# A change to a kernel

A Trainium2 kernel in raw Bass. Each change is traced through the code before it is run; then its result is given, and at the end why.

## The inputs

From the reference program:

~~~python
D_MODEL = 1024
BATCH = 1
SEQ = 1024
DEPTH = 1
DEC_BATCH = 8
DEC_SEQ = 8
PAST_LEN = 8192
PAGE_SIZE = 128
D_MIX = D_MODEL
GLA_WIDTH = D_MIX // 2
RG_WIDTH = D_MIX - GLA_WIDTH
N_GLA_HEADS = 4
GLA_DV = GLA_WIDTH // N_GLA_HEADS
GLA_DK = GLA_DV // 2
GLA_QK = N_GLA_HEADS * GLA_DK
GATE_RANK = 16
GATE_TAU = 16.0
GLA_CHUNK = 64
RG_BLOCKS = 8
RG_BLOCK_W = RG_WIDTH // RG_BLOCKS
RG_C = 8.0
CONV_W = 4
D_FF = -(-8 * D_MODEL // (3 * 256)) * 256
DN_ALPHA = (2.0 * DEPTH) ** 0.25
DN_BETA = (8.0 * DEPTH) ** -0.25
LN_EPS = 1e-5
RMS_EPS = 1e-6
IN_SIZES = (GLA_QK, GLA_QK, GLA_WIDTH, GLA_WIDTH, GATE_RANK, RG_WIDTH, RG_WIDTH)
D_IN = sum(IN_SIZES)
IN_SPLITS = tuple(int(s) for s in np.cumsum(IN_SIZES)[:-1])
kernel_name = "hymba_gla_rglru_deepnorm_step"
~~~

The reference program's inputs, by name, type and shape:

~~~text
x_prompt: float32 [1, 1024, 1024]
x_sample: float32 [8, 8, 1024]
state_gla: float32 [1, 8, 4, 64, 128]
state_rglru: float32 [1, 8, 512]
state_conv: float32 [1, 8, 3, 512]
w_in: float32 [1, 1024, 2576]
gla_w_gate: float32 [1, 16, 256]
gla_b_gate: float32 [1, 256]
gla_norm_g: float32 [1, 128]
rg_conv_w: float32 [1, 4, 512]
rg_conv_b: float32 [1, 512]
rg_w_a: float32 [1, 8, 64, 64]
rg_b_a: float32 [1, 512]
rg_w_x: float32 [1, 8, 64, 64]
rg_b_x: float32 [1, 512]
rg_lambda: float32 [1, 512]
w_out: float32 [1, 1024, 1024]
ln1_g: float32 [1, 1024]
ln1_b: float32 [1, 1024]
ffn_w_gate: float32 [1, 1024, 2816]
ffn_w_up: float32 [1, 1024, 2816]
ffn_w_down: float32 [1, 2816, 1024]
ln2_g: float32 [1, 1024]
ln2_b: float32 [1, 1024]
~~~

## The kernel

This version passes the check below. Parts that the changes do not touch are left out, as marked.

~~~python
from contextlib import ExitStack
import concourse.bass as bass
from concourse import mybir
F32 = mybir.dt.float32
F32R = mybir.dt.float32r
ACT = mybir.ActivationFunctionType
ALU = mybir.AluOpType
P = 128
D = 1024
KC = D // P
TP = 1024
NB, LS = 8, 8
TS = NB * LS
T = TP + TS
NT = -(-T // P)
CH = [(0, 364), (364, 362), (726, 362)]
CW = CH[0][1]
F = 2816
NF = F // P
NG = NF // 2
DK, DV, CHUNK = 64, 128, 64
STEPS = TP // P
RANK = 16
COL_Q, COL_G, COL_Z, COL_XR, COL_GR = 0, 1024, 1536, 1552, 2064
ALPHA = 2.0 ** 0.25
LN_EPS, RMS_EPS = 1e-5, 1e-6
N_Z, N_XR, N_QKV, N_GR, N_G, N_WO, N_FFN = 0, 1, 5, 13, 17, 21, 29
def tokens(i):
    return i * P, min(P, T - i * P)
def chunk_of(i):
    t0, w = tokens(i)
    return max(k for k, (c0, _) in enumerate(CH) if c0 < t0 + w)
def tiles_of(k):
    return -(-T // P) if k == 2 else (CH[k][0] + CH[k][1]) // P
def tiles_for(k):
    return -(-(CH[k][0] + CH[k][1]) // P)
WO_EARLY = 6
Z_AFTER = (3, 6, NT - 1)
def out_bank(n):
    return n % 8 if n < NT else (0, 1, 2, 7)[(n - NT) % 4]
class Steps:
    def __init__(self, eng, sem):
        self.eng, self.sem, self.base, self.k = eng, sem, 0, 0
    def __call__(self, ins):
        ins.then_inc(self.sem, 1)
        self.k += 1
        self.eng.wait_ge(self.sem, self.base + self.k)
    def enter(self, i, per):
        self.saved, self.per = self.base + self.k, per
        self.base, self.k = i * per + self.saved, 0
    def leave(self, n):
        assert self.k == self.per, (self.k, self.per)
        self.base, self.k = self.saved + n * self.per, 0
def build(nc, x_prompt, x_sample, state_gla, state_rglru, state_conv, w_in, gla_w_gate, gla_b_gate,
          gla_norm_g, rg_conv_w, rg_conv_b, rg_w_a, rg_b_a, rg_w_x, rg_b_x, rg_lambda, w_out,
          ln1_g, ln1_b, ffn_w_gate, ffn_w_up, ffn_w_down, ln2_g, ln2_b,
          y_prompt, y_sample, gla_p, rg_p, conv_p, gla_s, rg_s, conv_s):
    ctx = ExitStack()
    with ctx:
        def at(name, shape, offset, dt=F32):
            return nc.alloc_sbuf_tensor_at(name, shape, dt, offset=BASE + offset)
        def sem(name):
            return ctx.enter_context(nc.semaphore(name))
        BASE = 16512
        TB = T * 4
        R_HIGH, R_LOW = 0, 8 * TB
        R_OHS = 16 * TB
        R_X = R_OHS + NT * 4096
        R_G = R_X + 32768
        R_RING = R_G + 45056
        R_RAW = R_RING + 4 * TB
        R_CONST = R_RAW + 8192
        act_h = at("act_h", [P, KC, T], R_HIGH, F32R)
        act_l = at("act_l", [P, KC, T], R_LOW, F32R)
        qk = at("qk", [P, 4, T], R_OHS)
        xr = at("xr", [P, 4, T], R_OHS + 4 * TB)
        rows = at("rows", [P, NT, D], R_OHS)
        v = at("v", [P, 4, T], R_X)
        soft = at("soft", [P, 2, T], R_X)
        z = at("z", [RANK, T], R_X + 2 * TB)
        cum = at("cum", [P, 2, T], R_X + 4 * TB)
        m01 = at("m01", [P, T], R_X + 6 * TB)
        gw = at("gw", [P, 2, P], R_X + 7 * TB)
        x_in = at("x_in", [P, NT, D], R_G)
        xc, t1, t2, tn = (at(n, [P, T], R_G + j * TB) for j, n in enumerate(("xc", "t1", "t2", "tn")))
        gw4 = at("gw4", [P, 4, 2, P], R_G + 4 * TB)
        g_at = [R_G]
        def gla(name, shape, bufs=1):
            size = 4
            for s in shape[1:]:
                size *= s
            out = []
            for b in range(bufs):
                out.append(at(f"{name}{b}", shape, g_at[0]))
                g_at[0] += -(-size // 32) * 32
            return out
        eb, enb, een = gla("eb", [P, 2, P])[0], gla("enb", [P, 2, P])[0], gla("een", [P, 2, P])[0]
        qe = gla("qe", [P, 2, 2, P], 2)
        qi = gla("qi", [P, 2, 2, CHUNK], 2)
        ke = gla("ke", [P, 2, P], 2)
        ka = gla("ka", [P, 2, CHUNK], 2)
        k2 = gla("k2", [P, 2, P], 2)
        k2t = gla("k2t", [P, 2 * P], 2)
        vt = gla("vt", [P, 4 * DV], 2)
        sc = gla("sc", [P, 4, P], 2)
        s_p = gla("s_p", [P, 2, DV])[0]
        s_s = gla("s_s", [P, 2, NB, DV])[0]
        vb = [*gla("vb", [P, NB, DV]),
              at("vb1", [P, NB, DV], R_X + 6 * TB)]
        gx = gla("gx", [P, CW], 2)
        gt = gla("gt", [P, CW], 2)
        assert g_at[0] <= R_RING
        sq = at("sq", [P, T], R_X + 8192)
        sg = [at(f"sg{b}", [P, CW], R_X + 8192 + TB + b * 1472) for b in range(2)]
        rs = at("rs", [P, T], R_X + 24576)
        wh = [at(f"wh{b}", [P, KC, P], R_RING + b * 8192, F32R) for b in range(2)]
        wl = [at(f"wl{b}", [P, KC, P], R_RING + b * 8192 + 4096, F32R) for b in range(2)]
        raw = [at(f"raw{b}", [P, 1024], R_RAW + b * 4096) for b in range(2)]
        wo_h = [at(f"wo_h{b}", [P, KC, 512], r, F32R) for b, r in enumerate((R_G, R_X))]
        wo_l = [at(f"wo_l{b}", [P, KC, 512], r + 16384, F32R) for b, r in enumerate((R_G, R_X))]
        ln1 = at("ln1", [P, 2, D], R_G + 32768)
        gu_h = [[at(f"gu_h{m}{b}", [P, KC, P], R_G + m * 16384 + b * 8192, F32R) for b in range(2)] for m in range(2)]
        gu_l = [[at(f"gu_l{m}{b}", [P, KC, P], R_G + m * 16384 + b * 8192 + 4096, F32R) for b in range(2)]
                for m in range(2)]
        wd_h = [at(f"wd_h{b}", [P, D], R_X + b * 8192, F32R) for b in range(2)]
        wd_l = [at(f"wd_l{b}", [P, D], R_X + b * 8192 + 4096, F32R) for b in range(2)]
        ln2 = at("ln2", [P, 2, D], R_X + 16384)
        sl = [at(f"sl{b}", [P, CW], R_X + 24576 + b * 1472) for b in range(2)]
        hf = [at(f"hf{b}", [P, CW], R_X + 24576 + (2 + b) * 1472) for b in range(2)]
        hid_h = [at(f"hid_h{b}", [P, T], R_RING + b * TB, F32R) for b in range(2)]
        hid_l = [at(f"hid_l{b}", [P, T], R_RING + (2 + b) * TB, F32R) for b in range(2)]
        c_at = [R_CONST]
        def const(name, shape):
            size = 4
            for s in shape[1:]:
                size *= s
            out = at(name, shape, c_at[0])
            c_at[0] += -(-size // 32) * 32
            return out
        ident = const("ident", [P, P])
        causal = const("causal", [P, P])
        smask = const("smask", [TS, TS])
        ones = const("ones", [P, P])
        bmask = const("bmask", [TS, NB])
        par = const("par", [P, 35])
        cw = par[:, 0:16].rearrange("p (j c) -> p j c", j=4)
        cb, ba, bx, lam = (par[:, 16 + 4 * j:20 + 4 * j] for j in range(4))
        bg, gn = par[:, 32:34], par[:, 34:35]
        pk = const("pk", [P, 4, 4])
        hba, hbx, kp, kn = (pk[:, :, j] for j in range(4))
        cur = const("cur", [P, 4])
        e0, e1, e2, e3 = (const(n, [P, 4]) for n in ("e0", "e1", "e2", "e3"))
        eps = const("eps", [P, 1])
        res = const("res", [P, NG])
        dec = [const(f"dec{b}", [P, 2, NB]) for b in range(2)]
        dec2 = const("dec2", [P, 2])
        stats = [const(f"stats{b}", [P, 2, 6]) for b in range(2)]
        mv = [const(f"mv{b}", [P, 4]) for b in range(2)]
        wgate = at("wgate", [RANK, 2, P], R_X + 7 * TB + 1024)
        assert c_at[0] <= 229344 - BASE, c_at[0] - (229344 - BASE)
        st_in = at("st_in", [P, 4, 32], R_OHS + 8 * TB)
        st_out = at("st_out", [P, 4, 36], R_OHS + 8 * TB + 512)
        st_rows = at("st_rows", [36, 512], R_X)
        par_rows = at("par_rows", [35, P], R_X + 2048)
        ps = [ctx.enter_context(nc.psum_tensor(f"ps{b}", [P, 512], F32)) for b in range(8)]
        x_loaded = [sem(f"x_loaded{i}") for i in range(NT)]
        raw_loaded = [sem("raw_loaded0"), sem("raw_loaded1")]
        params_loaded, gw_loaded, state_loaded = sem("params_loaded"), sem("gw_loaded"), sem("state_loaded")
        gla_state_loaded, ln1_loaded, ln2_loaded = sem("gla_state_loaded"), sem("ln1_loaded"), sem("ln2_loaded")
        out_stored, states_stored = sem("out_stored"), sem("states_stored")
        ident_made, consts_made, gw_zeroed = sem("ident_made"), sem("consts_made"), sem("gw_zeroed")
        turned, turned_high, turned_low = sem("turned"), sem("turned_high"), sem("turned_low")
        w_high, w_low = sem("w_high"), sem("w_low")
        in_done, in_read = sem("in_done"), sem("in_read")
        zg_done, zg_read, soft_ready, cum_ready = sem("zg_done"), sem("zg_read"), sem("soft_ready"), sem("cum_ready")
        states_turned, states_read = sem("states_turned"), sem("states_read")
        states_back, states_rows = sem("states_back"), sem("states_rows")
        dve_step, act_step, pool_step = sem("dve_step"), sem("act_step"), sem("pool_step")
        lam_abs, lam_ready = sem("lam_abs"), sem("lam_ready")
        conv_ready, gates_done, gates_read = sem("conv_ready"), sem("gates_done"), sem("gates_read")
        decay_ready, room_ready, root_ready, h_ready = sem("decay_ready"), sem("room_ready"), sem("root_ready"), sem("h_ready")
        d_ready, exp_ready, prep_ready = sem("d_ready"), sem("exp_ready"), sem("prep_ready")
        a_done, b_done, tok_ready, sc_ready, o_ready = (sem(n) for n in ("a_done", "b_done", "tok_ready", "sc_ready", "o_ready"))
        vb_ready, kv_done, kv_read = sem("vb_ready"), sem("kv_done"), sem("kv_read")
        gx_ready, poly_ready, tanh_ready, gelu_done = (sem(n) for n in ("gx_ready", "poly_ready", "tanh_ready", "gelu_done"))
        sq_ready, ms_done, rs_ready, o_normed, sg_ready, yg_ready = (
            sem(n) for n in ("sq_ready", "ms_done", "rs_ready", "o_normed", "sg_ready", "yg_ready"))
        y_high, yr_high, y_low, y_low2 = sem("y_high"), sem("yr_high"), sem("y_low"), sem("y_low2")
        op_done, op_read = sem("op_done"), sem("op_read")
        var_ready, std_ready, ln_z, ln_done = sem("var_ready"), sem("std_ready"), sem("ln_z"), sem("ln_done")
        gate_done, up_done, silu_ready, hid_ready, hid_high, hid_low = (
            sem(n) for n in ("gate_done", "up_done", "silu_ready", "hid_ready", "hid_high", "hid_low"))
        down_done, down_read = sem("down_done"), sem("down_read")
        w_in_v = w_in.rearrange("l (c p) n -> p (l c) n", p=P)
        w_out_v = w_out.rearrange("l (c p) n -> p (l c) n", p=P)
        w_gu_v = [w.rearrange("l (c p) n -> p (l c) n", p=P) for w in (ffn_w_gate, ffn_w_up)]
        w_dn_v = ffn_w_down.rearrange("l f n -> (l f) n")
        xp_v = x_prompt.rearrange("b t d -> (b t) d")
        xs_v = x_sample.rearrange("b t d -> (b t) d")
        yp_v = y_prompt.rearrange("b t d -> (b t) d")
        ys_v = y_sample.rearrange("b t d -> (b t) d")
        def raw3(n, c=KC):
            return raw[n % 2][:, :].rearrange("p (c n) -> p c n", c=c)
        block = ctx.enter_context(nc.Block())
        @block.sync
        def _(sp):
            def x_rows(i):
                return xp_v[i * P:(i + 1) * P, :] if i < NT - 1 else xs_v
            def piece(n, slot, src, dst=None):
                if not isinstance(n, int) or n >= 2:
                    sp.wait_ge(w_low, n - 1)
                sp.dma_start(raw3(slot) if dst is None else dst, src).then_inc(raw_loaded[slot % 2], 16)
            def w_in_tile(col):
                return w_in_v[:, :, bass.ds(col, P)]
            sp.dma_start(x_in[:, 0, :], x_rows(0)).then_inc(x_loaded[0], 16)
            piece(0, 0, w_in_v[:, :, COL_Z:COL_Z + RANK], raw[0][:, 0:KC * RANK].rearrange("p (c n) -> p c n", c=KC))
            for i in range(1, 4):
                sp.dma_start(x_in[:, i, :], x_rows(i)).then_inc(x_loaded[i], 16)
            piece(1, 1, w_in_tile(COL_XR))
            for i in range(4, NT):
                w = tokens(i)[1]
                sp.dma_start(x_in[0:w, i, :], x_rows(i)).then_inc(x_loaded[i], 16)
            for n in range(2, 5):
                piece(n, n, w_in_tile(COL_XR + (n - 1) * P))
            sp.wait_ge(gw_zeroed, 1)
            for c in range(4):
                for m, w in enumerate((rg_w_a, rg_w_x)):
                    for q in range(2):
                        sp.dma_start(gw4[q * 64:q * 64 + 64, c, m, q * 64:q * 64 + 64],
                                     w[0, 2 * c + q]).then_inc(gw_loaded, 16)
            for p in range(2):
                sp.dma_start(s_s[:, p, :, :], state_gla[0, :, 2 * p:2 * p + 2].rearrange("b q d v -> (q d) b v")
# ... lines 233 to 247 left out
            sp.wait_ge(kv_read, STEPS + 2)
            sp.dma_start(gla_p[0, 0].rearrange("(p q) d v -> (q d) p v", q=2), s_p[:, :, :]).then_inc(states_stored, 16)
            for p in range(2):
                sp.dma_start(gla_s[0, :, 2 * p:2 * p + 2].rearrange("b q d v -> (q d) b v"),
# ... lines 252 to 263 left out
            def ffn_pieces(g):
                for j in range(2):
                    for m in range(2):
                        k = 3 * j + m
                        piece(g * 6 + (N_FFN + k), N_FFN + k, w_gu_v[m][:, :, bass.ds(g * 256 + j * P, P)])
                    k = 3 * j + 2
                    piece(g * 6 + (N_FFN + k), N_FFN + k, w_dn_v[bass.ds(g * 256 + j * P, P), :],
                          raw[(N_FFN + k) % 2][:, :])
# ... lines 272 to 284 left out
        def _(pool):
# ... lines 286 to 310 left out
            step(pool.memset(m01[:, :], 1.0))
            pool.memset(m01[:, 0:TP:CHUNK], 0.0)
            pool.memset(m01[:, TP:T:LS], 0.0)
            step(pool.memset(res[:, :], 1.0))
            step(pool.memset(res[:, 0:1], ALPHA))
            pool.memset(dec2[:, :], 0.0).then_inc(consts_made, 1)
            def low(n, slot, dst, src):
                pool.wait_ge(w_high, n + 1)
                pool.tensor_tensor(dst[0], src, dst[1].bitcast(F32), ALU.subtract).then_inc(w_low, 1)
            def ring_low(n, slot):
                low(n, slot, (wl[slot % 2][:, :, :], wh[slot % 2][:, :, :]), raw3(slot))
# ... lines 322 to 326 left out
            def gelu_poly(m):
                w = CH[m % 3][1]
                pool.wait_ge(gx_ready, m + 1)
                if m >= 2:
                    pool.wait_ge(gelu_done, m - 1)
                a, b = gx[m % 2][:, 0:w], gt[m % 2][:, 0:w]
                step(pool.tensor_tensor(b, a, a, ALU.mult))
                step(pool.tensor_scalar(b, b, 0.044715, 1.0, ALU.mult, ALU.add))
                pool.tensor_tensor(b, b, a, ALU.mult).then_inc(poly_ready, 1)
# ... lines 336 to 342 left out
            def wo_low(m):
                q, b = m % 4, m // 4
                low(N_WO + m, N_WO + m, (wo_l[b][:, 2 * q:2 * q + 2, :], wo_h[b][:, 2 * q:2 * q + 2, :]),
                    raw3(N_WO + m, 2))
# ... lines 347 to 355 left out
            def affine(i, ln, base):
                w = tokens(i)[1]
                pool.wait_ge(ln_z, base + i + 1)
                pool.tensor_tensor(rows[0:w, i, :], rows[0:w, i, :], ln[0:w, 1, :], ALU.add).then_inc(ln_done, 1)
# ... lines 360 to 362 left out
            def ffn_lows(g):
                for j in range(2):
                    for m in range(2):
                        k = 3 * j + m
                        low(g * 6 + (N_FFN + k), N_FFN + k, (gu_l[m][j][:, :, :], gu_h[m][j][:, :, :]), raw3(N_FFN + k))
                    k = 3 * j + 2
                    low(g * 6 + (N_FFN + k), N_FFN + k, (wd_l[j][:, :], wd_h[j][:, :]), raw[(N_FFN + k) % 2][:, :])
# ... lines 370 to 375 left out
        def _(act):
            step = Steps(act, act_step)
            def turn_high(n):
                i, g = n // 2, n % 2
                t0, w = tokens(i % NT)
                act.wait_ge(turned, n + 1)
                act.activation(act_h[:, 4 * g:4 * g + 4, t0:t0 + w],
                               ps[3 + n % 4][:, :].rearrange("p (c t) -> p c t", c=4)[:, :, 0:w],
                               ACT.Copy).then_inc(turned_high, 1)
            def high(n, slot, dst, src, uses):
                act.wait_ge(raw_loaded[slot % 2], uses)
                act.activation(dst, src, ACT.Copy).then_inc(w_high, 1)
            def loads(n, slot):
                return (n - slot % 2) * 8 + 16
            def ring_high(n, slot, wait=True):
                if wait:
                    act.wait_ge(in_done, n * 3 - 3)
                high(n, slot, wh[slot % 2][:, :, :], raw3(slot), loads(n, slot))
            def read(n, k, out, fn=ACT.Copy, also=None):
                c0, cn = CH[k]
                act.wait_ge(in_done, n * 3 + (k + 1))
                ins = act.activation(out, ps[k][:, 0:cn], fn)
                ins.then_inc(in_read, 1)
                return ins
# ... lines 400 to 426 left out
            def rg_tanh(i, k):
                c0, cn = CH[k]
                if k == 0:
                    act.wait_ge(h_ready, i + 1)
                act.wait_ge(gates_done, i * 3 + (k + 1))
                act.activation(t1[:, c0:c0 + cn], ps[3][:, 0:cn], ACT.Tanh, bias=cur[:, 0:1], scale=0.5)
                act.activation(t2[:, c0:c0 + cn], ps[4][:, 0:cn], ACT.Tanh, bias=cur[:, 1:2],
                               scale=0.5).then_inc(gates_read, 1)
# ... lines 435 to 437 left out
                def tile(j, k):
                    c0, cn = CH[k]
                    read(n + j, k, dst[:, bass.ds(i * 2 + j, 1), c0:c0 + cn])
# ... lines 441 to 462 left out
            def exps(s):
                w = tokens(s)[1]
                t0 = tokens(s)[0]
                act.wait_ge(d_ready, s + 1)
                act.activation(een[:, :, 0:w], een[:, :, 0:w], ACT.Exp, scale=1 / 16)
                act.activation(enb[:, :, 0:w], cum[:, :, t0:t0 + w], ACT.Exp, scale=-1 / 16)
                act.activation(eb[:, :, 0:w], cum[:, :, t0:t0 + w], ACT.Exp, scale=1 / 16).then_inc(exp_ready, 1)
            def to_tokens(s):
                w = tokens(s)[1]
                act.wait_ge(a_done, s + 1)
                act.activation(k2t[s % 2][0:w, :], ps[4][0:w, 0:2 * P], ACT.Copy)
                act.activation(vt[s % 2][0:w, :], ps[5][0:w, :], ACT.Copy).then_inc(tok_ready, 1)
            def gelu_tanh(m):
                w = CH[m % 3][1]
                act.wait_ge(poly_ready, m + 1)
                act.activation(gt[m % 2][:, 0:w], gt[m % 2][:, 0:w], ACT.Tanh,
                               scale=0.7978845608028654).then_inc(tanh_ready, 1)
            exps(0)
            for m in range(12):
# ... lines 482 to 486 left out
                act.wait_ge(in_done, n * 3 + k + 1)
                act.activation(gx[m % 2][:, 0:CH[k][1]], ps[k][:, 0:CH[k][1]], ACT.Copy).then_inc(gx_ready, 1)
                if k == 2:
                    ring_high(n + 2, n + 2)
# ... lines 491 to 494 left out
                if m == STEPS + 1:
                    act.wait_ge(states_back, 1)
                    act.activation(st_rows[:, :], ps[4][0:36, :], ACT.Copy).then_inc(states_rows, 1)
                if m == STEPS + 2:
                    act.wait_ge(o_ready, STEPS + 1)
                    act.activation(sq[:, :], qk[:, 0, :], ACT.Square).then_inc(sq_ready, 1)
            gelu_tanh(11)
            def wo_high(m):
                q, b = m % 4, m // 4
                n = N_WO + m
                high(n, n, wo_h[b][:, 2 * q:2 * q + 2, :], raw3(n, 2), loads(n, n))
            for h in range(4):
                n = N_G + h
                if h:
                    act.wait_ge(o_normed, h)
                for k, (c0, cn) in enumerate(CH):
                    act.wait_ge(ms_done, 3 * h + k + 1)
                    ins = act.activation(rs[:, c0:c0 + cn], ps[3 + k][:, 0:cn], ACT.Ln, bias=eps[:, 0:1])
                step(ins)
                act.activation(rs[:, :], rs[:, :], ACT.Exp, scale=-0.5).then_inc(rs_ready, 1)
                if h < 3:
                    act.activation(sq[:, :], qk[:, h + 1, :], ACT.Square).then_inc(sq_ready, 1)
                if h == 2:
                    act.wait_ge(states_stored, 16 * 7)
                if h == 3:
                    act.wait_ge(gelu_done, 12)
                if h >= 2:
                    for m in range(4 * (h - 2), min(4 * (h - 2) + 4, WO_EARLY)):
                        wo_high(m)
                for k, (c0, cn) in enumerate(CH):
                    u = 3 * h + k
                    if u >= 2:
                        act.wait_ge(yg_ready, u - 1)
                    act.wait_ge(in_done, n * 3 + k + 1)
                    act.activation(sg[u % 2][:, 0:cn], ps[k][:, 0:cn], ACT.Silu).then_inc(sg_ready, 1)
                    if h == 3:
                        new = range(tiles_of(k - 1) if k else 0, tiles_of(k))
                        for i in new:
                            t0, w = tokens(i)
                            act.activation(act_h[:, 4:8, t0:t0 + w], xr[:, :, t0:t0 + w], ACT.Copy).then_inc(yr_high, 1)
                        act.wait_ge(yg_ready, u + 1)
                        for i in new:
                            t0, w = tokens(i)
                            act.activation(act_h[:, 0:4, t0:t0 + w], qk[:, :, t0:t0 + w], ACT.Copy).then_inc(y_high, 1)
                if h < 2:
                    ring_high(n + 2, n + 2)
            for m in range(WO_EARLY, 8):
                wo_high(m)
            def root(i, base):
                w = tokens(i)[1]
                act.wait_ge(var_ready, base + i + 1)
                act.activation(mv[i % 2][0:w, 1:2], mv[i % 2][0:w, 1:2], ACT.Sqrt).then_inc(std_ready, 1)
            def ffn_highs(g, j):
                for m in range(2):
                    k = 3 * j + m
                    n = g * 6 + (N_FFN + k)
                    high(n, N_FFN + k, gu_h[m][j][:, :, :], raw3(N_FFN + k), loads(n, N_FFN + k))
                return 3 * j + 2
            def down_high(g, j):
                k = 3 * j + 2
                n = g * 6 + (N_FFN + k)
                high(n, N_FFN + k, wd_h[j][:, :], raw[(N_FFN + k) % 2][:, :], loads(n, N_FFN + k))
            act.wait_ge(op_done, NT)
            for i in range(NT):
                root(i, 0)
                if i == 5:
                    ffn_highs(0, 0)
                if i >= 1:
                    for n in (2 * (i - 1), 2 * (i - 1) + 1):
                        turn_high(2 * NT + n)
            for n in (2 * NT - 2, 2 * NT - 1):
                turn_high(2 * NT + n)
            act.wait_ge(op_done, 2 * NT)
            down_high(0, 0)
            ffn_highs(0, 1)
            down_high(0, 1)
            def unit(g, u):
                j, k = u // 3, u % 3
                c0, cn = CH[k]
                act.wait_ge(gate_done, g * 6 + (u + 1))
                act.activation(sl[u % 2][:, 0:cn], ps[u % 2][:, 0:cn], ACT.Silu).then_inc(silu_ready, 1)
            def unit_high(g, u):
                j, k = u // 3, u % 3
                c0, cn = CH[k]
                act.wait_ge(hid_ready, g * 6 + (u + 1))
                act.activation(hid_h[j][:, c0:c0 + cn], hf[u % 2][:, 0:cn], ACT.Copy).then_inc(hid_high, 1)
            def ffn(g, more):
                for u in range(6):
                    unit(g, u)
                    if u:
                        unit_high(g, u - 1)
                    if more and u == 3:
                        act.wait_ge(up_done, g * 6 + 3)
                        ffn_highs(g + 1, 0)
                unit_high(g, 5)
                if more:
                    act.wait_ge(down_done, g * (2 * NT) + 2 * NT)
                    down_high(g + 1, 0)
                    act.wait_ge(up_done, g * 6 + 6)
                    ffn_highs(g + 1, 1)
                    down_high(g + 1, 1)
            with act.Fori(0, NG - 1) as g:
                ffn(g, True)
            ffn(NG - 1, False)
            for i in range(NT):
                root(i, NT)
        @block.vector
        def _(dve):
            step = Steps(dve, dve_step)
            def turn_low(n):
                i, g = n // 2, n % 2
                t0, w = tokens(i % NT)
                dve.wait_ge(turned_high, n + 1)
                dve.tensor_tensor(act_l[:, 4 * g:4 * g + 4, t0:t0 + w],
                                  ps[3 + n % 4][:, :].rearrange("p (c t) -> p c t", c=4)[:, :, 0:w],
                                  act_h[:, 4 * g:4 * g + 4, t0:t0 + w].bitcast(F32),
                                  ALU.subtract).then_inc(turned_low, 1)
            for n in range(2 * NT):
                turn_low(n)
            dve.memset(gw4[:, :, :, :], 0.0).then_inc(gw_zeroed, 1)
            dve.wait_ge(states_turned, 1)
            dve.tensor_copy(par[:, :], ps[7][:, P:P + 35])
            dve.tensor_copy(st_in[:, :, :], ps[7][:, 0:128].rearrange("p (c n) -> p c n", c=4)).then_inc(states_read, 1)
            dve.wait_ge(lam_ready, 1)
            step(dve.tensor_scalar(e1[:, :], e0[:, :], 2.0, None, ALU.add))
            step(dve.reciprocal(e1[:, :], e1[:, :]))
            step(dve.tensor_tensor(e1[:, :], e0[:, :], e1[:, :], ALU.mult))
            step(dve.tensor_tensor(e2[:, :], e1[:, :], e1[:, :], ALU.mult))
            step(dve.tensor_scalar(e3[:, :], e2[:, :], 1 / 17, None, ALU.mult))
            for q in range(15, 1, -2):
                step(dve.scalar_tensor_tensor(out=e3[:, :], in0=e3[:, :], scalar=1.0 / q, in1=e2[:, :],
                                              op0=ALU.add, op1=ALU.mult))
            step(dve.scalar_tensor_tensor(out=e3[:, :], in0=e3[:, :], scalar=1.0, in1=e1[:, :],
                                          op0=ALU.add, op1=ALU.mult))
            step(dve.tensor_scalar(e2[:, :], lam[:, :], -1.0, 0.0, ALU.mult, ALU.max))
            step(dve.scalar_tensor_tensor(out=e3[:, :], in0=e3[:, :], scalar=2.0, in1=e2[:, :],
                                          op0=ALU.mult, op1=ALU.add))
            dve.tensor_scalar(kp, e3[:, :], 2.0, None, ALU.mult)
            dve.tensor_scalar(kn, e3[:, :], -4.0, None, ALU.mult).then_inc(h_ready, 1)
            dve.tensor_scalar(hba, ba[:, :], 0.5, None, ALU.mult)
            step(dve.tensor_scalar(hbx, bx[:, :], 0.5, None, ALU.mult))
            dve.wait_ge(soft_ready, 1)
            dve.wait_ge(consts_made, 1)
            step(dve.scalar_tensor_tensor(out=cum[:, :, :], in0=cum[:, :, :], scalar=0.0, in1=soft[:, :, :],
                                          op0=ALU.min, op1=ALU.subtract))
            for p in range(2):
                ins = dve.tensor_tensor_scan(cum[:, p, :], m01[:, :], cum[:, p, :], 0.0, ALU.mult, ALU.add)
            ins.then_inc(cum_ready, 1)
            dve.wait_ge(in_read, 3 * N_QKV)
            dve.wait_ge(gw_loaded, 16 * 16)
            def sample(tile, a, b):
                return tile.rearrange("p (b t) -> p b t", b=NB)[:, :, a:b]
            def rg_conv(ch, k):
                one = bass.ds(ch, 1)
                x_t = xr[:, one, :].rearrange("p o t -> p (o t)")
                c0, c1 = CH[k][0], CH[k][0] + CH[k][1]
                if k == 0:
                    dve.tensor_copy(gw[:, :, :], gw4[:, one, :, :].rearrange("p o m n -> p (o m) n"))
                    dve.tensor_copy(cur[:, :], pk[:, one, :].rearrange("p o k -> p (o k)"))
                step(dve.tensor_scalar(xc[:, c0:c1], x_t[:, c0:c1], cw[:, 3, one], cb[:, one], ALU.mult, ALU.add))
                for d in range(1, 4):
                    tap = cw[:, 3 - d, one]
                    a, b = max(c0, d), min(c1, TP)
                    ins = dve.scalar_tensor_tensor(out=xc[:, a:b], in0=x_t[:, a - d:b - d], scalar=tap, in1=xc[:, a:b],
                                                   op0=ALU.mult, op1=ALU.add)
                    if c1 > TP:
                        s_x = x_t[:, TP:T]
                        s_c = xc[:, TP:T]
                        dve.scalar_tensor_tensor(out=sample(s_c, d, LS), in0=sample(s_x, 0, LS - d), scalar=tap,
                                                 in1=sample(s_c, d, LS), op0=ALU.mult, op1=ALU.add)
                        hist = st_in[:, one, 0:24].rearrange("p o (b w) -> p (o b) w", w=3)[:, :, 3 - d:3]
                        ins = dve.scalar_tensor_tensor(out=sample(s_c, 0, d), in0=hist, scalar=tap,
                                                       in1=sample(s_c, 0, d), op0=ALU.mult, op1=ALU.add)
                    if d < 3:
                        step(ins)
                ins.then_inc(conv_ready, 1)
            def rg_decay(ch):
                dve.wait_ge(decay_ready, ch + 1)
                step(dve.scalar_tensor_tensor(out=tn[:, :], in0=t1[:, :], scalar=1.0, in1=tn[:, :],
                                              op0=ALU.add, op1=ALU.mult))
                dve.tensor_scalar(t1[:, :], tn[:, :], -1.0, 1.0, ALU.mult, ALU.add)
                step(dve.scalar_tensor_tensor(out=tn[:, :], in0=tn[:, :], scalar=2.0, in1=tn[:, :],
                                              op0=ALU.subtract, op1=ALU.mult))
                dve.tensor_scalar(tn[:, :], tn[:, :], 0.0, None, ALU.min).then_inc(room_ready, 1)
                step(dve.scalar_tensor_tensor(out=t2[:, :], in0=t2[:, :], scalar=1.0, in1=xc[:, :],
                                              op0=ALU.add, op1=ALU.mult))
            def rg_scan(ch):
                one = bass.ds(ch, 1)
                x_t = xr[:, one, :].rearrange("p o t -> p (o t)")
                dve.tensor_copy(st_out[:, one, 0:3], xr[:, one, TP - 3:TP])
                dve.tensor_copy(st_out[:, one, 3:27].rearrange("p o (b w) -> p (o b) w", w=3), sample(x_t[:, TP:T], LS - 3, LS))
                dve.wait_ge(root_ready, ch + 1)
                step(dve.scalar_tensor_tensor(out=t2[:, :], in0=t2[:, :], scalar=0.5, in1=tn[:, :],
                                              op0=ALU.mult, op1=ALU.mult))
                first_a, first_u = sample(t1[:, TP:T], 0, 1), sample(t2[:, TP:T], 0, 1)
                h0 = st_in[:, one, 24:32].rearrange("p o (b w) -> p (o b) w", w=1)
                tmp = tn[:, 0:NB].rearrange("p (b w) -> p b w", w=1)
                step(dve.tensor_tensor(tmp, first_a, h0, ALU.mult))
                dve.tensor_tensor(first_u, first_u, tmp, ALU.add)
                step(dve.memset(first_a, 0.0))
                step(dve.tensor_tensor_scan(x_t, t1[:, :], t2[:, :], 0.0, ALU.mult, ALU.add))
                dve.tensor_copy(st_out[:, one, 27:28], xr[:, one, TP - 1:TP])
                dve.tensor_copy(st_out[:, one, 28:36].rearrange("p o (b w) -> p (o b) w", w=1),
                                sample(x_t[:, TP:T], LS - 1, LS)).then_inc(h_ready, 1)
            for k in range(3):
                rg_conv(0, k)
            with dve.Fori(0, 3) as i:
                step.enter(i, 16)
                rg_decay(i)
                rg_conv(i + 1, 0)
                rg_scan(i)
                rg_conv(i + 1, 1)
                rg_conv(i + 1, 2)
                step.leave(3)
            rg_decay(3)
            rg_scan(3)
            dve.wait_ge(h_ready, 5)
            for b in range(2):
                dve.memset(qe[b][:, :, :, :], 0.0)
                dve.memset(qi[b][:, :, :, :], 0.0)
                dve.memset(sc[b][:, :, :], 0.0)
            step(dve.memset(s_p[:, :, :], 0.0))
            def spread(s):
                t0, w = tokens(s)
                c = CHUNK if s < STEPS else LS
                b = cum[:, :, t0:t0 + w].rearrange("p a (n c) -> p a n c", c=c)
                dve.tensor_tensor(een[:, :, 0:w].rearrange("p a (n c) -> p a n c", c=c),
                                  b[:, :, :, c - 1:c].broadcast_to([P, 2, w // c, c]), b,
                                  ALU.subtract).then_inc(d_ready, 1)
            def prep(s):
                t0, w = tokens(s)
                b = s % 2
                c = CHUNK if s < STEPS else LS
                if s >= 2:
                    dve.wait_ge(b_done, s - 1)
                dve.wait_ge(exp_ready, s + 1)
                for q in range(2):
                    r = slice(64 * q, 64 * q + 64)
                    dve.scalar_tensor_tensor(out=qe[b][r, :, q, 0:w], in0=qk[r, 0:2, t0:t0 + w], scalar=DK ** -0.5,
                                             in1=eb[r, :, 0:w], op0=ALU.mult, op1=ALU.mult)
                dve.tensor_tensor(ke[b][:, :, 0:w], qk[:, 2:4, t0:t0 + w], enb[:, :, 0:w], ALU.mult)
                dve.tensor_copy(dec[b][:, :, 0:w // c], eb[:, :, c - 1:w:c])
                if s < STEPS:
                    dve.tensor_tensor(ka[b][:, :, :], qk[:, 2:4, t0:t0 + 64], een[:, :, 0:64], ALU.mult)
                    step(dve.tensor_tensor(k2[b][:, :, 64:128], qk[:, 2:4, t0 + 64:t0 + 128], een[:, :, 64:128], ALU.mult))
                    for q in range(2):
                        r = slice(64 * q, 64 * q + 64)
                        dve.tensor_tensor(qi[b][r, :, q, :], qe[b][r, :, q, 64:128],
                                          dec[b][r, :, 0:1].broadcast_to([64, 2, 64]), ALU.mult)
                    dve.tensor_tensor(k2[b][:, :, 0:64], ka[b][:, :, :],
                                      dec[b][:, :, 1:2].broadcast_to([P, 2, 64]), ALU.mult).then_inc(prep_ready, 1)
                else:
                    dve.tensor_tensor(k2[b][:, :, 0:w], qk[:, 2:4, t0:t0 + w], een[:, :, 0:w],
                                      ALU.mult).then_inc(prep_ready, 1)
            def mask(s):
                b = s % 2
                dve.wait_ge(a_done, s + 1)
                if s < STEPS:
                    p3 = ps[3][:, :].rearrange("p (h c) -> p h c", h=4)
                    dve.tensor_tensor(sc[b][0:64, :, :], p3[0:64, :, :],
                                      causal[0:64, :].rearrange("p (o c) -> p o c", o=1).broadcast_to([64, 4, P]), ALU.mult)
                    dve.tensor_tensor(sc[b][64:128, :, 64:128], p3[64:128, :, 64:128],
                                      causal[64:128, 64:128].rearrange("p (o c) -> p o c", o=1).broadcast_to([64, 4, 64]),
                                      ALU.mult).then_inc(sc_ready, 1)
                else:
                    dve.tensor_tensor(sc[b][0:TS, :, 0:TS], ps[3][0:TS, :].rearrange("p (h c) -> p h c", h=4)[:, :, 0:TS],
                                      smask[:, :].rearrange("p (o c) -> p o c", o=1).broadcast_to([TS, 4, TS]),
                                      ALU.mult).then_inc(sc_ready, 1)
            def take(s):
                t0, w = tokens(s)
                b = s % 2
                if s < STEPS:
                    step(dve.tensor_tensor(dec2[:, :], dec[b][:, :, 0], dec[b][:, :, 1], ALU.mult))
                dve.wait_ge(b_done, s + 1)
                dve.tensor_copy(qk[:, :, t0:t0 + w], ps[6][:, :].rearrange("p (h c) -> p h c", h=4)[:, :, 0:w]
                                ).then_inc(o_ready, 1)
                if s < STEPS:
                    for p in range(2):
                        ins = dve.scalar_tensor_tensor(out=s_p[:, p, :], in0=s_p[:, p, :], scalar=dec2[:, p:p + 1],
                                                       in1=ps[7][:, p * DV:p * DV + DV], op0=ALU.mult, op1=ALU.add)
                    ins.then_inc(kv_read, 1)
            def gelu(m):
                c, (c0, cn) = m // 3, CH[m % 3]
                a, b = gx[m % 2][:, 0:cn], gt[m % 2][:, 0:cn]
                dve.wait_ge(tanh_ready, m + 1)
                step(dve.scalar_tensor_tensor(out=b, in0=b, scalar=1.0, in1=a, op0=ALU.add, op1=ALU.mult))
                dve.scalar_tensor_tensor(out=xr[:, c, c0:c0 + cn], in0=b, scalar=0.5, in1=xr[:, c, c0:c0 + cn],
                                         op0=ALU.mult, op1=ALU.mult).then_inc(gelu_done, 1)
            def spread_v(h):
                if h == 0:
                    dve.wait_ge(tok_ready, STEPS + 1)
                elif h >= 2:
                    dve.wait_ge(kv_done, h - 1)
                dve.tensor_tensor(vb[h % 2][0:TS, :, :],
                                  vt[STEPS % 2][0:TS, h * DV:(h + 1) * DV].rearrange("p (o v) -> p o v", o=1).broadcast_to([TS, NB, DV]),
                                  bmask[:, :].rearrange("p (b o) -> p b o", o=1).broadcast_to([TS, NB, DV]),
                                  ALU.mult).then_inc(vb_ready, 1)
            spread(0)
            prep(0)
            def sample_state(p):
                dve.wait_ge(kv_done, 2 * p + 2)
                for e in range(NB):
                    ins = dve.scalar_tensor_tensor(
                        out=s_s[:, p, e, :], in0=s_s[:, p, e, :], scalar=dec[STEPS % 2][:, p, e:e + 1],
                        in1=ps[3 if e < 4 else 7][:, (e % 4) * DV:(e % 4 + 1) * DV], op0=ALU.mult, op1=ALU.add)
                ins.then_inc(kv_read, 1)
            for m in range(12):
                if m >= 2:
                    gelu(m - 2)
                if m + 1 <= STEPS:
                    if m:
                        dve.wait_ge(prep_ready, m + 1)
                    spread(m + 1)
                if m <= STEPS:
                    mask(m)
                if 1 <= m <= STEPS + 1:
                    take(m - 1)
                if m + 1 <= STEPS:
                    prep(m + 1)
                if m == STEPS:
                    spread_v(0)
                    spread_v(1)
                if m == STEPS + 1:
                    sample_state(0)
                    spread_v(2)
                    spread_v(3)
                if m == STEPS + 2:
                    sample_state(1)
            gelu(10)
            gelu(11)
            for h in range(4):
                dve.wait_ge(rs_ready, h + 1)
                dve.scalar_tensor_tensor(out=qk[:, h, :], in0=qk[:, h, :], scalar=gn[:, 0:1], in1=rs[:, :],
                                         op0=ALU.mult, op1=ALU.mult).then_inc(o_normed, 1)
                dve.wait_ge(o_normed, h + 1)
                for k, (c0, cn) in enumerate(CH):
                    u = 3 * h + k
                    dve.wait_ge(sg_ready, u + 1)
                    dve.tensor_tensor(qk[:, h, c0:c0 + cn], qk[:, h, c0:c0 + cn], sg[u % 2][:, 0:cn],
                                      ALU.mult).then_inc(yg_ready, 1)
            for i in range(NT):
                t0, w = tokens(i)
# ... lines 837 to 839 left out
            def out_read(i, half):
                w = tokens(i)[1]
                n = half * NT + i
                dve.wait_ge(x_loaded[i], 32)
                dve.wait_ge(op_done, n + 1)
                r = rows[0:w, i, half * 512:half * 512 + 512]
                ins = dve.scalar_tensor_tensor(out=r, in0=r, scalar=ALPHA, in1=ps[out_bank(n)][0:w, :],
                                               op0=ALU.mult, op1=ALU.add)
                ins.then_inc(op_read, 1)
            def norm_a(i):
                w = tokens(i)[1]
                st, m = stats[i % 2], mv[i % 2]
                for half in range(2):
                    ins = dve.bn_stats(st[0:w, half, :], rows[0:w, i, half * 512:half * 512 + 512])
                step(ins)
                step(dve.bn_aggr(m[0:w, 0:2], st[0:w, :, :]))
                step(dve.tensor_scalar(m[0:w, 1:2], m[0:w, 1:2], LN_EPS, None, ALU.add))
                dve.reciprocal(m[0:w, 1:2], m[0:w, 1:2]).then_inc(var_ready, 1)
            def norm_b(i, base, ln):
                w = tokens(i)[1]
                m = mv[i % 2]
                dve.wait_ge(std_ready, base + i + 1)
                r = rows[0:w, i, :]
                step(dve.tensor_scalar(r, r, m[0:w, 0:1], m[0:w, 1:2], ALU.subtract, ALU.mult))
                dve.tensor_tensor(r, r, ln[0:w, 0, :], ALU.mult).then_inc(ln_z, 1)
# ... lines 865 to 905 left out
        def _(pe):
            def turn(n, rows_t, w):
                g = n % 2
                if n >= 4:
                    pe.wait_ge(turned_low, n - 3)
                for c in range(4):
                    f = (4 * g + c) * P
                    ins = pe.transpose(ps[3 + n % 4][:, c * P:c * P + w], rows_t[0:w, f:f + P], ident[0:w, 0:w])
                ins.then_inc(turned, 1)
            def split_product(out, terms):
                last = len(terms) - 1
                for c, (sh, sl_, mh, ml) in enumerate(terms):
                    pe.matmul(out, sh, mh, start=(c == 0), stop=False)
                    pe.matmul(out, sh, ml, start=False, stop=False)
                    ins = pe.matmul(out, sl_, mh, start=False, stop=(c == last))
                return ins
# ... lines 922 to 968 left out
            def gates(ch, k):
                c0, cn = CH[k]
                pe.wait_ge(conv_ready, ch * 3 + (k + 1))
                if k:
                    pe.wait_ge(gates_read, ch * 3 + k)
                pe.matmul(ps[3][:, 0:cn], gw[:, 0, :], xc[:, c0:c0 + cn], start=True, stop=True)
                pe.matmul(ps[4][:, 0:cn], gw[:, 1, :], xc[:, c0:c0 + cn], start=True, stop=True).then_inc(gates_done, 1)
# ... lines 976 to 982 left out
            def scores(s):
# ... lines 984 to 990 left out
                for p in range(2):
                    heads = slice(2 * p, 2 * p + 2)
                    if s < STEPS:
                        pe.matmul(p3[0:64, heads, 0:64], ke[b][:, p, 0:64], qe[b][:, p, :, 0:64], start=True, stop=True)
                        pe.matmul(p3[0:64, heads, 64:128], ka[b][:, p, :], qe[b][:, p, :, 64:128], start=True, stop=True)
                        pe.matmul(p3[64:128, heads, 64:128], ke[b][:, p, 64:128], qe[b][:, p, :, 64:128],
                                  start=True, stop=True)
                    else:
                        pe.matmul(p3[0:w, heads, 0:w], ke[b][:, p, 0:w], qe[b][:, p, :, 0:w], start=True, stop=True)
                for p in range(2):
                    pe.transpose(ps[4][0:w, p * P:(p + 1) * P], k2[b][:, p, 0:w], ident[:, :])
# ... lines 1002 to 1004 left out
            def attend(s):
# ... lines 1006 to 1014 left out
                for h in range(4):
                    p, q = h // 2, h % 2
                    o = ps[6][:, h * P:h * P + w]
                    pe.matmul(o, vt[b][0:w, h * DV:(h + 1) * DV], sc[b][0:w, h, 0:w], start=True, stop=False)
                    if s < STEPS:
                        pe.matmul(ps[6][:, h * P:h * P + 64], s_p[:, p, :], qe[b][:, p, q, 0:64], start=False, stop=False)
                        ins = pe.matmul(ps[6][:, h * P + 64:h * P + 128], s_p[:, p, :], qi[b][:, p, q, :],
                                        start=False, stop=True)
                    else:
                        for e in range(NB):
                            ins = pe.matmul(ps[6][:, h * P + e * LS:h * P + (e + 1) * LS], s_s[:, p, e, :],
                                            qe[b][:, p, q, e * LS:(e + 1) * LS], start=False, stop=(e == NB - 1))
                if s < STEPS:
                    for h in range(4):
# ... lines 1029 to 1033 left out
            def sample_kv(h):
                p, q = h // 2, h % 2
                pe.wait_ge(vb_ready, h + 1)
                if h == 2:
                    pe.wait_ge(kv_read, STEPS + 1)
                for e, bank in enumerate((3, 7)):
                    ins = pe.matmul(ps[bank][64 * q:64 * q + 64, :], k2t[STEPS % 2][0:TS, h * DK:(h + 1) * DK],
                                    vb[h % 2][0:TS, 4 * e:4 * e + 4, :], start=True, stop=True)
                ins.then_inc(kv_done, 1)
# ... lines 1043 to 1055 left out
            def mean_square(h):
                pe.wait_ge(sq_ready, h + 1)
                if h:
                    pe.wait_ge(rs_ready, h)
                for k, (c0, cn) in enumerate(CH):
                    pe.matmul(ps[3 + k][:, 0:cn], ones[:, :], sq[:, c0:c0 + cn], start=True, stop=True
                              ).then_inc(ms_done, 1)
# ... lines 1063 to 1125 left out
_INS = ["x_prompt", "x_sample", "state_gla", "state_rglru", "state_conv", "w_in", "gla_w_gate", "gla_b_gate",
        "gla_norm_g", "rg_conv_w", "rg_conv_b", "rg_w_a", "rg_b_a", "rg_w_x", "rg_b_x", "rg_lambda", "w_out",
        "ln1_g", "ln1_b", "ffn_w_gate", "ffn_w_up", "ffn_w_down", "ln2_g", "ln2_b"]
_OUTS = [(1, 1024, 1024), (8, 8, 1024), (1, 1, 4, 64, 128), (1, 1, 512), (1, 1, 3, 512),
         (1, 8, 4, 64, 128), (1, 8, 512), (1, 8, 3, 512)]
def kernel(**inputs):
# ... lines 1132 to 1136 left out
    for name in _INS:
        a = _np.ascontiguousarray(inputs[name])
        arrays[f"in_{name}"] = a
        args.append(nc.dram_tensor(f"in_{name}", a.shape, mybir.dt.from_np(a.dtype), kind="ExternalInput").ap())
    for i, shape in enumerate(_OUTS):
        args.append(nc.dram_tensor(f"out_{i}", shape, F32, kind="ExternalOutput").ap())
# ... lines 1143 to 1146 left out
~~~

## The check

Each version is built for the chip and then run in the instruction-level simulator with its race detector on. The run must end, and the outputs must be finite and agree with the reference within bounds. A version can fail by a data race, a semaphore race, a deadlock, NaN or inf, wrong values, a read of memory that it has not written, or a refusal by the build. The simulator fills memory that was never written with NaN and refuses most reads of bytes that still belong to an earlier tile.

## Change 1, to the kernel above

~~~diff
--- before.py
+++ after.py
@@ -94,22 +94,23 @@
                 out.append(at(f"{name}{b}", shape, g_at[0]))
                 g_at[0] += -(-size // 32) * 32
             return out
-        eb, enb, een = gla("eb", [P, 2, P])[0], gla("enb", [P, 2, P])[0], gla("een", [P, 2, P])[0]
-        qe = gla("qe", [P, 2, 2, P], 2)
-        qi = gla("qi", [P, 2, 2, CHUNK], 2)
         ke = gla("ke", [P, 2, P], 2)
         ka = gla("ka", [P, 2, CHUNK], 2)
         k2 = gla("k2", [P, 2, P], 2)
         k2t = gla("k2t", [P, 2 * P], 2)
         vt = gla("vt", [P, 4 * DV], 2)
+        gx = gla("gx", [P, CW], 2)
+        eb, enb, een = gla("eb", [P, 2, P])[0], gla("enb", [P, 2, P])[0], gla("een", [P, 2, P])[0]
+        g_at[0] = R_G + 4 * TB + 4096
+        qe = gla("qe", [P, 2, 2, P], 2)
+        qi = gla("qi", [P, 2, 2, CHUNK], 2)
         sc = gla("sc", [P, 4, P], 2)
         s_p = gla("s_p", [P, 2, DV])[0]
         s_s = gla("s_s", [P, 2, NB, DV])[0]
         vb = [*gla("vb", [P, NB, DV]),
               at("vb1", [P, NB, DV], R_X + 6 * TB)]
-        gx = gla("gx", [P, CW], 2)
-        gt = gla("gt", [P, CW], 2)
-        assert g_at[0] <= R_RING
+        gt = [at(f"gt{b}", [P, CW], R_OHS + NT * 4096 - 2944 + b * 1472) for b in range(2)]
+        assert g_at[0] <= R_RING, (g_at[0], R_RING)
         sq = at("sq", [P, T], R_X + 8192)
         sg = [at(f"sg{b}", [P, CW], R_X + 8192 + TB + b * 1472) for b in range(2)]
         rs = at("rs", [P, T], R_X + 24576)
@@ -612,6 +613,11 @@
             for n in range(2 * NT):
                 turn_low(n)
             dve.memset(gw4[:, :, :, :], 0.0).then_inc(gw_zeroed, 1)
+            for b in range(2):
+                dve.memset(qe[b][:, :, :, :], 0.0)
+                dve.memset(qi[b][:, :, :, :], 0.0)
+                dve.memset(sc[b][:, :, :], 0.0)
+            step(dve.memset(s_p[:, :, :], 0.0))
             dve.wait_ge(states_turned, 1)
             dve.tensor_copy(par[:, :], ps[7][:, P:P + 35])
             dve.tensor_copy(st_in[:, :, :], ps[7][:, 0:128].rearrange("p (c n) -> p c n", c=4)).then_inc(states_read, 1)
@@ -709,11 +715,6 @@
             rg_decay(3)
             rg_scan(3)
             dve.wait_ge(h_ready, 5)
-            for b in range(2):
-                dve.memset(qe[b][:, :, :, :], 0.0)
-                dve.memset(qi[b][:, :, :, :], 0.0)
-                dve.memset(sc[b][:, :, :], 0.0)
-            step(dve.memset(s_p[:, :, :], 0.0))
             def spread(s):
                 t0, w = tokens(s)
                 c = CHUNK if s < STEPS else LS
~~~

### Trace

1. Hunks, in order.
 - Hunk 1 reorders the R_G buffers: ke, ka, k2, k2t, vt, gx, eb/enb/een first, a jump of g_at to R_G + 4*TB + 4096, then qe, qi, sc, s_p, s_s, vb. gt leaves R_G for R_OHS + NT*4096 - 2944. The assert gains a message.
 - Hunk 2 adds memsets of qe, qi, sc and s_p after the gw4 memset, with one `step`.
 - Hunk 3 removes the same memsets after `dve.wait_ge(h_ready, 5)`.

2. Space in R_G, with TB = 4352. ke ends at 2048, ka 3072, k2 5120, k2t 7168, vt 11264, gx 14208 (2 x 1472), eb/enb/een 17280. That is below 4*TB = 17408, where gw4 starts; gw4 ends at 21504. Then qe ends at 25600, qi 27648, sc 31744, s_p 32768, s_s 40960, vb 45056. R_RING - R_G = 45056, so the `<=` holds exactly.

3. Can the early memsets hit live bytes? They cover 21504..32768, over x_in tiles 5 to 7. Every `turn_low(n)` precedes them on DVE and waits `turned_high`, itself behind `turned`, the PE reads. xc, t1, t2, tn occupy 0..17408 and gw4 17408..21504, so the recurrence cannot overwrite the zeros. Closed by those ranges.

4. Is the step count still right? One `step` moves from after the Fori to before it. `enter` saves `self.base + self.k`, and the body still takes 16. Consistent.

5. s_s moves to 32768..40960. Its load follows `sp.wait_ge(gw_zeroed, 1)`, after all turns, so x_in tile 8 is finished. ln1 now covers s_s exactly; it formerly covered the last 1024 bytes of s_s. The ln1 wait is left out, so nothing is concluded from it.

6. gx now lies at 11264..14208, inside wo_h[0]. `wo_high(0..3)` runs at h = 2, after ACT waits `o_normed` 2. DVE posts that after gelu(11), whose gx read is closed by `step`; Pool's gx reads precede through poly_ready and tanh_ready. Ordered. The first gx write comes after exps(0), behind d_ready from spread(0), after rg_scan(3), so t2 and tn are dead.

7. gt's new place: R_OHS + 36864 - 2944 = R_OHS + 33920. gt0 uses 33920..35376 and gt1 35392..36848. What lives there? xr is 17408..34816, st_in 34816..35328, st_out 35328..35904. st_in is last read by rg_scan(3), ordered earlier. The other two need tracing.

8. xr overlap: 34816 - 33920 = 896 bytes, 224 floats, so xr[:, 3, 864:1088]. rg_scan(3) puts h there. gelu_poly(0) writes `b` = gt0[:, 0:364] over it, and gt0 is reused at m = 2, 4, ..., 10. gelu(11) then reads `xr[:, c, c0:c0 + cn]` with c = 3, tokens 726..1087, and multiplies by leftover gelu scratch. That is finite and wrong on every schedule.

9. st_out overlap: gt1 covers all of st_out except its first 64 bytes. rg_scan fills st_out; ACT copies its transpose from ps[4] at m = STEPS+1 = 9 after `states_back`. Each scores(s) up to s = 8 overwrites ps[4], whose values to_tokens(8) must take first, so PE reads st_out after scores(8). Meanwhile gelu_poly(1), (3), (5) and (7), ACT's tanh and DVE's gelu write gt1.

10. Does anything order that PE read with the gt1 writes? gelu_poly(9) waits gx_ready 10 and gelu_done 8. ACT posts gx_ready 10 before its `states_back` wait. DVE's gelu(7), at m = 9, waits only tanh_ready 8 and writes gt1 with no PE signal in that chain. The printed waits supply no edge from the st_out transposes to both writers. The exact place of those transposes is left out; before project unit 9, in_done would order poly(9) but not gelu(7).

11. Late reuse: the rows reload of tile 8 covers gt; its wait is left out.

12. Weighing: the R_G repacking and the moved memsets hold. The gt move is broken twice. Wrong values in xr chunk 3 and the state outputs are certain, while the PE read of st_out against gelu's writes to gt1 is an unordered pair the detector should report during the run. The forecast is a data race first, with wrong values as the alternative.

Verdict before the run: it fails with a data race (chance of passing: 3 in 100).

### Result

The version failed with a data race.

~~~text
RaceCondition: Single-core race (core 0)
READ(st_out_152) without proper synchronization with prior op WRITE(gt1_92) which is DVE instruction #338, but this READ is only synchronized with DVE instructions through #335.
Prior Instruction I-2159 : DVE TensorScalarPtr wait:S[tanh_ready]>=8 out=[dt.float32@gt1_92_set:[[364, 128], [1, 362]]] in=[dt.float32@gt1_92_set:[[364, 128], [1, 362]], 1, dt.float32@gx1_77_set:[[364, 128], [1, 362]]] op0=AluOpType.add reverse0=False op1=AluOpType.mult reverse1=False apply_transpose=False is_tensor_scalar_addr=False is_scalar_tensor_tensor=True is_tensor_tensor_scan=False negate_second_output=False  update:S[dve_step]++1
Current Instruction I-3927 :  PE Matmult out=[dt.float32@ps4_set:[[512, 36], [1, 128]]] in=[dt.float32@ident_129_set:[[128, 128], [1, 128]], dt.float32@st_out_152_set:[[144, 128], [1, 36]]] start_tensor_calc=True stop_tensor_calc=True is_transpose=True tile_size=(128, 64) tile_position=(0, 0) 
~~~

## Trying a fix

Steps 9 and 10 found this: I-3927 is PE's transpose of `st_out` into `ps4`, and I-2159, DVE #338, is gelu(7)'s first write of `gt1` after tanh_ready 8; PE is ordered only through #335. Moving `gt` must also cure step 8's xr overlap.

~~~diff
--- before.py
+++ after.py
@@ -110,5 +110,5 @@
         vb = [*gla("vb", [P, NB, DV]),
               at("vb1", [P, NB, DV], R_X + 6 * TB)]
-        gt = [at(f"gt{b}", [P, CW], R_OHS + NT * 4096 - 2944 + b * 1472) for b in range(2)]
+        gt = [at(f"gt{b}", [P, CW], R_G + 4 * TB + b * 1472) for b in range(2)]
         assert g_at[0] <= R_RING, (g_at[0], R_RING)
         sq = at("sq", [P, T], R_X + 8192)
~~~

The two buffers take 2944 of gw4's 4096 bytes, clear of xr, st_out and the zeroed qe. gw4 is last read by rg_conv(3, 0), before d_ready 1 and hence before gelu_poly(0). Later wo_low(0) reuses the bytes behind w_high, which follows o_normed 2 and gelu(11). The main remaining risk is the left-out ln1 wait, since ln1 now covers all of s_s. Chance of passing: 87 in 100.

The patched version passed the check.

The run confirms that gt placed at R_G + 4 * TB passes; it was not run on a chip. The patch cures the fault: gt shares no bytes with st_out or xr, and no wait was added. It gives up only the change's R_OHS address for gt; the repacking and early memsets stay. The left-out ln1 wait raised no report. No other printed place needs mending.

## Why change 1 failed

The rule is that a write may reuse another buffer's bytes only if it is ordered after every earlier access to them and no value in them is still to be read. Raw placement with `at` checks no overlap, and the waits of the gelu chain do not order gt's writes with the reads of st_out.

Before the change gt came last in the R_G sequence, at 40832 to 43776, while st_out lay in R_OHS, so the two needed no order.

A chip would be harmed: by the code the rg_p, conv_p, rg_s and conv_s data would be mixed with scratch. The skill's overview also says engines run in parallel and synchronize only through semaphores. Not run on a chip.

The trace in hindsight. The forecast was right. One clause of step 10 is too strong: "no PE signal in that chain" overlooks that ACT posts gx_ready 8 after `act.wait_ge(in_done, n * 3 + k + 1)`, a wait on PE; the message shows that this signal does not order the st_out transposes, so the step's conclusion holds. Steps 9 and 10 decided it.

Recounted: xr ends at 34816, so gt0 at 33920 takes 896 bytes, 224 floats; the Fori body's 16 steps are 3 + 9 + 4; vb ends at 45056.

Step 10 left the transposes' place open; the result settles that they are unordered with gelu(7). The failure left step 5's ln1 wait open; the patched version keeps s_s at 32768 to 40960 and passed, so that placement held in the check. Step 11's reuse no longer touches gt. The xr fault of step 8 was never run to comparison; the patched version lacks it, since gt is no longer in R_OHS.

To carry over. When a scratch buffer is moved to a hand-computed offset, add up in bytes every buffer placed in that range, then check for each one that its last use is ordered before the scratch's writes on every engine, or that its first write is ordered after the scratch's last use.
